# A change to a kernel

A Trainium2 kernel in raw Bass. Each change is traced through the code before it is run; then its result is given, and at the end why.

## The inputs

From the reference program:

~~~python
D_MODEL = 1024
BATCH = 1
SEQ = 512
DEPTH = 2
DEC_BATCH = 1
DEC_SEQ = 64
PAST_LEN = 512
CHUNK = 64
NORM_EPS = 1e-6
GLA_HEADS = 4
GLA_DV = D_MODEL // 2 // GLA_HEADS
GLA_DK = GLA_DV // 2
GLA_K = GLA_HEADS * GLA_DK
GLA_V = GLA_HEADS * GLA_DV
GLA_LR = 16
GLA_GATE_NORMALIZER = 16.0
RWKV_N = 64
RWKV_C = D_MODEL // 2
RWKV_HEADS = RWKV_C // RWKV_N
RWKV_W_LR = 64
RWKV_A_LR = 64
RWKV_G_LR = 128
RWKV_GN_EPS = 64e-5
GLA_COLS = 2 * GLA_K + 2 * GLA_V + GLA_LR
RWKV_COLS = 3 * RWKV_C + RWKV_W_LR + RWKV_A_LR + RWKV_G_LR
IN_COLS = GLA_COLS + RWKV_COLS
MIX_WIDTH = GLA_V + RWKV_C
D_FF = 2816
CONV_W = 3
kernel_name = 'hymba_gla_rwkv7_convffn_stream_step'
_drawn_inputs = setup_inputs
def setup_inputs(seed: int = 0) -> dict:
    key = jax.random.key(seed)
    ks = jax.random.split(key, 30)
    f32 = jnp.float32
    def nrm(k, shape, s):
        return jax.random.normal(k, shape, f32) * s
    return {
        'x_prompt': nrm(ks[0], (BATCH, SEQ, D_MODEL), 1.0),
        'x_sample': nrm(ks[1], (DEC_BATCH, DEC_SEQ, D_MODEL), 1.0),
        'state_gla': nrm(ks[2], (DEPTH, DEC_BATCH, GLA_HEADS, GLA_DK, GLA_DV), 0.1),
        'state_rwkv': nrm(ks[3], (DEPTH, DEC_BATCH, RWKV_HEADS, RWKV_N, RWKV_N), 0.1),
        'state_rwkv_shift': nrm(ks[4], (DEPTH, DEC_BATCH, RWKV_COLS), 1.0),
        'cache_ffn_conv': nrm(ks[5], (DEPTH, DEC_BATCH, CONV_W - 1, D_FF), 1.0),
        'norm_mix': 1.0 + nrm(ks[6], (DEPTH, D_MODEL), 0.02),
        'w_in': nrm(ks[7], (DEPTH, D_MODEL, IN_COLS), D_MODEL ** -0.5),
        'gla_gate_w2': nrm(ks[8], (DEPTH, GLA_LR, GLA_K), GLA_LR ** -0.5),
        'gla_gate_b': nrm(ks[9], (DEPTH, GLA_K), 0.1),
        'gla_norm_w': 1.0 + nrm(ks[10], (DEPTH, GLA_DV), 0.02),
        'rwkv_mu': jax.random.uniform(ks[11], (DEPTH, RWKV_COLS), f32),
        'rwkv_w0': nrm(ks[12], (DEPTH, RWKV_C), 0.5),
        'rwkv_w2': nrm(ks[13], (DEPTH, RWKV_W_LR, RWKV_C), 0.1),
        'rwkv_a0': nrm(ks[14], (DEPTH, RWKV_C), 0.1),
        'rwkv_a2': nrm(ks[15], (DEPTH, RWKV_A_LR, RWKV_C), 0.1),
        'rwkv_g2': nrm(ks[16], (DEPTH, RWKV_G_LR, RWKV_C), RWKV_G_LR ** -0.5),
        'rwkv_k_k': 0.85 + nrm(ks[17], (DEPTH, RWKV_C), 0.05),
        'rwkv_k_a': 1.0 + nrm(ks[18], (DEPTH, RWKV_C), 0.05),
        'rwkv_r_k': nrm(ks[19], (DEPTH, RWKV_HEADS, RWKV_N), 0.1),
        'rwkv_ln_w': 1.0 + nrm(ks[20], (DEPTH, RWKV_C), 0.02),
        'rwkv_ln_b': nrm(ks[21], (DEPTH, RWKV_C), 0.01),
        'w_out': nrm(ks[22], (DEPTH, MIX_WIDTH, D_MODEL), MIX_WIDTH ** -0.5),
        'norm_ffn': 1.0 + nrm(ks[23], (DEPTH, D_MODEL), 0.02),
        'ffn_w_up': nrm(ks[24], (DEPTH, D_MODEL, 2 * D_FF), D_MODEL ** -0.5),
        'ffn_conv_w': nrm(ks[25], (DEPTH, CONV_W, D_FF), CONV_W ** -0.5),
        'ffn_conv_b': nrm(ks[26], (DEPTH, D_FF), 0.01),
        'ffn_w_down': nrm(ks[27], (DEPTH, D_FF, D_MODEL), D_FF ** -0.5),
        'norm_final': 1.0 + nrm(ks[28], (D_MODEL,), 0.02),
    }
def setup_inputs(seed=0):
    import zlib
    import numpy as np
    out = dict(_drawn_inputs(seed))
    spreads = {}
    factors = {'gla_norm_w': 4.079,
     'rwkv_k_k': 14.052,
     'rwkv_ln_w': 5.299,
     'rwkv_ln_b': 21.455,
     'ffn_conv_b': 6.909,
     'norm_final': 7.498}
    for name, (base, spread) in spreads.items():
        noise = np.random.default_rng([zlib.crc32(name.encode()), seed]).standard_normal(out[name].shape)
        drawn = base * np.exp(spread * noise) if base else spread * noise
        out[name] = __import__('jax').numpy.asarray(drawn.astype(out[name].dtype))
    for name, factor in factors.items():
        out[name] = (out[name] * factor).astype(out[name].dtype)
    return out
~~~

## The kernel

This version passes the check below. Parts that the changes do not touch are left out, as marked.

~~~python
from contextlib import ExitStack
import concourse.bass as bass
from concourse import mybir
F32 = mybir.dt.float32
F32R = mybir.dt.float32r
BF16 = mybir.dt.bfloat16
ALU = mybir.AluOpType
ACT = mybir.ActivationFunctionType
P = 128
D = 1024
SEQ = 512
DEC = 64
DEPTH = 2
TOK = SEQ + DEC
C = 64
HT = TOK // 2
NCH = TOK // C
KT = D // P
GH, GDV = 4, 128
GDK = 64
GK, GV = GH * GDK, GH * GDV
RC, RN = 512, 64
NP = RC // P
GLA_COLS = 2 * GK + 2 * GV + 16
RWKV_COLS = 3 * RC + 256
IN_COLS = GLA_COLS + RWKV_COLS
RT = RWKV_COLS // P
GT = (2 * GK + 2 * GV) // P
LR_AT = 96
F = 2816
HALVES = 2
FT = F // P // HALVES
CP = C + 1
EPS = 1e-6
GN_EPS = 64e-5
KAPPA = 0.6065306597126334
LN2 = 0.6931471805599453
ROWS_A, ROWS_B = {}, {}
# ... lines 39 to 44 left out
NA = _n
# ... lines 46 to 49 left out
NB = _n
PAIRS = dict(rwkv=0, gla=RT // 2, out=RT // 2 + GT // 2, ffn=RT // 2 + GT // 2 + KT // 2)
FFN_PAIRS = FT + KT // 2
PAIRS_OF_LAYER = PAIRS["ffn"] + HALVES * FFN_PAIRS
N_ROWS = 17
A_TANH, A_W, A_A, A_SQ, A_LN, A_GE, N_PRE_ACT = 1, 3, 7, 11, 15, 23, 26
D_ZERO, D_KK, D_MAX, D_ABS, N_PRE_DVE = 2, 3, 11, 32, 38
N_PRE_PE = 14
F_STEPS = 9
R_STEPS = 4
N_CONSTS = 46
def turn(s, l, pair, after_lowrank=True):
    if s == 0:
        return l * (PAIRS_OF_LAYER + 1) + pair + (1 if after_lowrank else 0)
    return l * PAIRS_OF_LAYER + pair
PE_C = ["g_scores", "g_tok", "gramA", "gramB", "g_out", "g_state", "tokA", "tokB",
        "D2A", "D2B", "D4A", "T2A", "D4B", "T2B", "D8A", "T4A", "D8B", "T4B",
        "D16A", "T8A", "D16B", "T8B", "T16A", "T16B",
        "ZA", "ZB", "Z1A", "Z1B", "Z2A", "Z2B", "UA", "UB", "YA", "SA", "YB", "SB", "bonus"]
AC_C = ["P", "Pinv", "Eg", "Ei", "g_tok", "g_even", "g_odd", "tokA", "tokB", "D2A", "D2B",
        "D4A", "D4B", "D8A", "D8B", "D16A", "D16B", "ZA", "ZB", "Z1A", "Z1B", "UA", "UB", "YA", "YB"]
DV_C = ["qe", "ke", "at", "bt", "kt", "g_scores", "DA", "EA", "TA", "QA", "KA", "XA",
        "DB", "EB", "TB", "QB", "KB", "XB",
        "Sg0", "Sg1", "T2A", "T2B", "T4A", "T4B", "T8A", "T8B", "T16A", "T16B", "Z2A", "Z2B",
        "StA", "StB", "bonus", "gate"]
PO_C = ["rt", "vs", "vgs", "kd", "bh", "kh", "stp", "rk1", "rk"]
PE_P = ["ymean", "orms", "yvar"]
AC_P = ["osq", "ysq", "yln", "oln", "rstd"]
DV_P = ["yc", "yn", "on", "ybonus", "y"]
PO_P = ["yw", "yb", "o"]
def program(nc, x_prompt, x_sample, state_gla, state_rwkv, state_rwkv_shift, cache_ffn_conv,
# ... lines 81 to 84 left out
    with ExitStack() as ctx:
        def sb(name, shape, dt=F32, scope=ctx):
            return scope.enter_context(nc.sbuf_tensor(name, shape, dt))
        def sem(name):
            return ctx.enter_context(nc.semaphore(name))
# ... lines 90 to 96 left out
        m_si = sb("m_si", [P, P])
# ... lines 98 to 112 left out
        raw = [sb(f"raw{s}", [P, FT * P]) for s in range(2)]
        whi = [sb(f"whi{s}", [P, FT * P], F32R) for s in range(2)]
        wlo = [sb(f"wlo{s}", [P, FT * P], F32R) for s in range(2)]
        T = [sb(f"T{i}", [P, 580]) for i in range(4)]
# ... lines 117 to 120 left out
        taken = 0
        def cut(shape):
            nonlocal taken
            sizes, n = shape[1:], 1
            for size in sizes:
                n *= size
            piece = work[:, taken:taken + n]
            taken += n
            assert taken <= 2 * KT * TOK
            names = "abcd"[:len(sizes)]
            return piece.rearrange(f"p ({' '.join(names)}) -> p {' '.join(names)}",
                                   **dict(zip(names[1:], sizes[1:])))
        Pp = cut([P, NP, CP])
        Pinv = cut([P, NP, C])
        AR = cut([P, NP, 2 * C])
        Bt = cut([P, NP, C])
        Kt = cut([P, NP, C])
        Bh = cut([P, NP, C])
        Kh = cut([P, NP, C])
        Vs = cut([P, NP, C])
        StP = cut([P, NP, C])
        rk = cut([P, NP, C])
        QM = cut([P, NP, C])
        KM = cut([P, NP, 2 * C])
        Et = cut([P, NP, C])
        DE = [cut([P, 2, 2, 2, P]) for _ in range(2)]
# ... lines 147 to 151 left out
        Sg = cut([P, 2, GDV])
        Eg = cut([P, 2, C])
        Ei = cut([P, 2, C])
        qe = cut([P, 2, C])
        ke = cut([P, 2, C])
        kd = cut([P, 2, C])
        Vgs = cut([P, GH, C])
        scm = cut([P, 2, C])
        gtok = cut([P, 2 * GDV + 2 * C])
        Och = cut([P, GH, C])
        Yc = T[0][:, 0:NP * C].rearrange("p (a b) -> p a b", b=C)
        On = T[0][:, NP * C:2 * NP * C].rearrange("p (a b) -> p a b", b=C)
        SQ = T[1][:, 0:2 * NP * C]
        SQy = T[1][:, 0:NP * C].rearrange("p (a b) -> p a b", b=C)
        SQo = T[1][:, NP * C:2 * NP * C].rearrange("p (a b) -> p a b", b=C)
        BV = T[2][:, 0:NP * C].rearrange("p (a b) -> p a b", b=C)
# ... lines 168 to 184 left out
        R = sb("R", [P, RT, TOK])
        KK = sb("KK", [P, NP, TOK])
        KA = sb("KA", [P, NP, TOK])
        cum = sb("cum", [P, NP, NCH * CP])
        G = sb("G", [P, GT, TOK])
# ... lines 190 to 192 left out
        PS = [ctx.enter_context(nc.psum_tensor(f"ps{i}", [P, 1024], F32)) for i in range(4)]
        def bank(b):
            return PS[b // 2][:, 512 * (b % 2):512 * (b % 2) + 512]
        pq = [bank(0), bank(2)]
        tt = [bank(1), bank(3)]
        gm, oE, oO, stat = bank(4), bank(5), bank(6), bank(7)
        nsum = PS[2]
        def acc(t):
            return t.rearrange("p (b t) -> p b t", t=512)[:, :, 0:HT]
        def by_half(ap):
            return ap.rearrange("p (b t) -> p b t", t=HT)
        def pair3(ap, n=C):
            return ap.rearrange("p (a b) -> p a b", b=n)
        def pcol(name, j=0, n=1):
            at, _ = ROWS_A[name] if name in ROWS_A else (NA + ROWS_B[name][0], 0)
            return par[:, at + j:at + j + n]
# ... lines 209 to 236 left out
        pe_c, ac_c, dv_c, po_c = sem("pe_c"), sem("ac_c"), sem("dv_c"), sem("po_c")
        pe_p, ac_p, dv_p, po_p = sem("pe_p"), sem("ac_p"), sem("dv_p"), sem("po_p")
        m_hi = sem("m_hi")
        m_lo = sem("m_lo")
        up_pad = sem("up_pad")
        f_dve, f_gelu, f_hi = sem("f_dve"), sem("f_gelu"), sem("f_hi")
        kept = sem("kept")
        waited = sem("waited")
        states_out = sem("states_out")
        rows_turned, rows_copied = sem("rows_turned"), sem("rows_copied")
# ... lines 247 to 249 left out
        def apart(engine):
            engine.sem_inc(waited)
        block = ctx.enter_context(nc.Block())
        NORMS = 2
        BLOCKS = [(0, DEC)] + [(DEC + P * b, P) for b in range(SEQ // P)]
        @block.sync
        def _(sp):
            sp.dma_start(xin[0:DEC, 0, :], x_sample[0]).then_inc(x_loaded, 16)
            sp.dma_start(xin[:, 1:5, :], x_prompt[0].rearrange("(b p) d -> p b d", p=P)).then_inc(x_loaded, 16)
            with sp.Fori(0, DEPTH) as l:
                def rows(name, src):
                    t, o, n = (rows_a, *ROWS_A[name]) if name in ROWS_A else (rows_b, *ROWS_B[name])
                    sp.dma_start(t[o:o + n, :], src).then_inc(rows_loaded, 16)
                sp.wait_ge(par_turned, l)
                rows("norm_mix", norm_mix[l].rearrange("(k p) -> k p", p=P))
# ... lines 265 to 277 left out
                def load(s, k, dst, src):
                    sp.wait_ge(w_lo[s], k)
                    sp.dma_start(dst, src).then_inc(w_loaded[s], 16)
                def in_tile(s, k, col):
                    load(s, k, raw[s][:, 0:KT * P].rearrange("p (k m) -> p k m", m=P),
                         w_in[l].rearrange("(k p) c -> p k c", p=P)[:, :, bass.ds(col, P)])
# ... lines 284 to 320 left out
        def _(po):
            e = nc.gpsimd
            n = 0
            def const(ins):
                nonlocal n
                n += 1
                ins.then_inc(consts, 1)
                po.wait_ge(consts, n)
            def keep(out, pattern, base, mult):
                const(e.affine_select(out=out, in_=out, compare_op=ALU.is_ge, fill=0.0, base=base,
                                      pattern=pattern, channel_multiplier=mult))
# ... lines 332 to 361 left out
            def split(s, k, width):
                po.wait_ge(w_hi[s], k + 1)
                e.tensor_tensor(wlo[s][:, 0:width], raw[s][:, 0:width], whi[s][:, 0:width].bitcast(F32),
                                ALU.subtract).then_inc(w_lo[s], 1)
            assert n == N_CONSTS, n
            with po.Fori(0, DEPTH) as l:
# ... lines 368 to 374 left out
                for s in range(2):
                    split(s, turn(s, l, PAIRS["out"]), KT * P)
                def after(i, cc):
                    m = l * NCH + i
                    po.wait_ge(dv_p, m * len(DV_P) + DV_P.index("yn") + 1)
                    e.tensor_tensor(Yc, Yc, pcol("ln_w", 0, NP).unsqueeze(2).broadcast_to([P, NP, C]), ALU.mult)\
                     .then_inc(po_p, 1)
                    po.wait_ge(po_p, m * len(PO_P) + 1)
                    e.tensor_tensor(Yc, Yc, pcol("ln_b", 0, NP).unsqueeze(2).broadcast_to([P, NP, C]), ALU.add)\
                     .then_inc(po_p, 1)
                    po.wait_ge(dv_p, m * len(DV_P) + DV_P.index("on") + 1)
                    e.tensor_tensor(G[:, 4:8, cc], On, G[:, 8:12, cc], ALU.mult).then_inc(po_p, 1)
                def chunk(i, first):
                    n = l * NCH + i
                    cc = bass.ds(i * C, C)
                    def mine(name):
                        po.wait_ge(po_c, n * len(PO_C) + PO_C.index(name) + 1)
                    def act(name):
                        po.wait_ge(ac_c, n * len(AC_C) + AC_C.index(name) + 1)
                    def dve(name):
                        po.wait_ge(dv_c, n * len(DV_C) + DV_C.index(name) + 1)
                    if not first:
                        po.wait_ge(pe_c, (n - 1) * len(PE_C) + PE_C.index("YB") + 1)
# ... lines 398 to 401 left out
                    act("P")
                    e.tensor_tensor(AR[:, :, C:2 * C], R[:, 0:4, cc], Pp[:, :, 1:CP], ALU.mult).then_inc(po_c, 1)
                    e.tensor_copy(Vs[:, :, :], R[:, 8:12, cc]).then_inc(po_c, 1)
                    e.tensor_copy(Vgs[:, :, :], G[:, 4:8, cc]).then_inc(po_c, 1)
                    dve("ke")
                    act("Eg")
                    e.tensor_tensor(kd[:, :, :], ke[:, :, :], Eg[:, :, C - 1:C].broadcast_to([P, 2, C]), ALU.mult)\
                     .then_inc(po_c, 1)
                    last = Pp[:, :, C:CP].broadcast_to([P, NP, C])
                    dve("bt")
                    e.tensor_tensor(Bh[:, :, :], Bt[:, :, :], last, ALU.mult).then_inc(po_c, 1)
                    dve("kt")
                    e.tensor_tensor(Kh[:, :, :], Kt[:, :, :], last, ALU.mult).then_inc(po_c, 1)
                    if not first:
                        po.wait_ge(dv_c, (n - 1) * len(DV_C) + DV_C.index("StB") + 1)
                        po.wait_ge(st_dve, l * 3 + 3)
                    e.tensor_tensor(StP[:, :, :], St[:, :, :], last, ALU.mult).then_inc(po_c, 1)
                    if not first:
                        po.wait_ge(pe_c, (n - 1) * len(PE_C) + PE_C.index("bonus") + 1)
                    e.tensor_tensor(rk[:, :, :], R[:, 0:4, cc], R[:, 4:8, cc], ALU.mult).then_inc(po_c, 1)
                    mine("rk1")
                    e.tensor_tensor(rk[:, :, :], rk[:, :, :], r_k64[:, :].unsqueeze(2).broadcast_to([P, NP, C]),
                                    ALU.mult).then_inc(po_c, 1)
                chunk(0, True)
                with po.Fori(1, NCH) as i:
# ... lines 427 to 440 left out
        def _(pe):
            e = nc.tensor
            def both(out, lhsT, rhs, start, stop):
                e.matmul(acc(out)[:, 0], lhsT, rhs[:, 0:HT], start=start, stop=stop)
                return e.matmul(acc(out)[:, 1], lhsT, rhs[:, HT:TOK], start=start, stop=stop)
            def turned(out, src, one, h):
                if h.start == 0:
                    return e.transpose(out, src, one)
                return e.matmul(out, src, one, start=True, stop=True)
            def passes(s, hi, lo, kt, kts):
                wh = whi[s][:, kt * P:(kt + 1) * P]
                wl = wlo[s][:, kt * P:(kt + 1) * P]
                for lhsT, rhs, a, z in ((wh, hi[:, kt], kt == 0, False), (wh, lo[:, kt], False, False),
                                        (wl, hi[:, kt], False, kt == kts - 1)):
                    mm = both(PS[s], lhsT, rhs, a, z)
                return mm
            def first_pair(l, pair, after_lowrank, ready, count):
                for s in range(2):
                    k = turn(s, l, pair, after_lowrank)
                    pe.wait_ge(w_lo[s], k + 1)
                    pe.wait_ge(psum_free[s], k)
                for kt in range(KT):
                    pe.wait_ge(ready, count + kt + 1)
                    for s in range(2):
                        mm = passes(s, xh, xl, kt, KT)
                        if kt == KT - 1:
                            mm.then_inc(tile_done[s], 1)
            def dense(s, k, hi, lo, kts):
                pe.wait_ge(w_lo[s], k + 1)
                pe.wait_ge(psum_free[s], k)
                for kt in range(kts):
                    mm = passes(s, hi, lo, kt, kts)
                mm.then_inc(tile_done[s], 1)
# ... lines 474 to 481 left out
            def norm_sum(c):
                pe.wait_ge(n_acc, (c + 1) * (KT + 1))
                both(nsum, mean128[:, :], nacc, True, True).then_inc(n_sum, 1)
            with pe.Fori(0, DEPTH) as l:
# ... lines 486 to 526 left out
                def turn_state(src):
                    for p in range(NP):
                        for hp in range(2):
                            h = slice(64 * hp, 64 * hp + 64)
                            mm = turned(stat[h, p * C:(p + 1) * C], src[h, p, :], ident2[h, :], h)
                    mm.then_inc(st_pe, 1)
# ... lines 533 to 539 left out
                def after_a(i):
                    m = l * NCH + i
                    pe.wait_ge(ac_c, m * len(AC_C) + AC_C.index("YB") + 1)
                    pe.wait_ge(dv_c, m * len(DV_C) + DV_C.index("gate") + 1)
                    e.matmul(stat[:, 0:NP * C], mean64[:, :], Ych[:, :, :].rearrange("p a b -> p (a b)"),
                             start=True, stop=True).then_inc(pe_p, 1)
                    pe.wait_ge(ac_p, m * len(AC_P) + AC_P.index("osq") + 1)
                    e.matmul(oE[:, NP * C:2 * NP * C], mean128[:, :], SQ[:, NP * C:2 * NP * C],
                             start=True, stop=True).then_inc(pe_p, 1)
                def after_b(i):
                    m = l * NCH + i
                    pe.wait_ge(ac_p, m * len(AC_P) + AC_P.index("ysq") + 1)
                    e.matmul(oE[:, 0:NP * C], mean64[:, :], SQ[:, 0:NP * C], start=True, stop=True)\
                     .then_inc(pe_p, 1)
                def chunk(i, first):
                    n = l * NCH + i
                    def act(name, m=n):
                        pe.wait_ge(ac_c, m * len(AC_C) + AC_C.index(name) + 1)
                        apart(pe)
                    def dve(name, m=n):
                        pe.wait_ge(dv_c, m * len(DV_C) + DV_C.index(name) + 1)
                        apart(pe)
                    def pool(name, m=n):
                        pe.wait_ge(po_c, m * len(PO_C) + PO_C.index(name) + 1)
                        apart(pe)
                    def heads(X):
                        for q in range(2):
                            for hp in range(2):
                                yield 2 * X + q, slice(64 * hp, 64 * hp + 64), q
# ... lines 569 to 571 left out
                    for q in range(2):
                        for hp in range(2):
                            h = slice(64 * hp, 64 * hp + 64)
                            mm = e.matmul(gm[h, q * C:(q + 1) * C], ke[h, q, :], qe[h, q, :], start=True, stop=True)
                    mm.then_inc(pe_c, 1)
                    pool("kd")
                    for q in range(2):
# ... lines 579 to 582 left out
                    mm.then_inc(pe_c, 1)
                    if not first:
                        after_b(i - 1)
                    dve("kt")
                    pool("rt")
                    for X in range(2):
                        for p, h, q in heads(X):
                            e.matmul(pq[X][h, q * P:(q + 1) * P], Bt[h, p, :], AR[h, p, :], start=True, stop=True)
                            e.matmul(pq[X][h, 256 + q * P:256 + (q + 1) * P], Kt[h, p, :], AR[h, p, :],
                                     start=True, stop=True)
                            mm = e.matmul(tt[X][h, q * C:(q + 1) * C], AR[h, p, 0:C], Bt[h, p, :],
                                          start=True, stop=True)
                        mm.then_inc(pe_c, 1)
                    dve("g_scores")
                    act("g_tok")
                    if not first:
                        pe.wait_ge(ac_p, (n - 1) * len(AC_P) + AC_P.index("oln") + 1)
                    for q in range(2):
                        for hp, o in ((0, oE), (1, oO)):
                            h = slice(64 * hp, 64 * hp + 64)
                            e.matmul(o[:, q * C:(q + 1) * C], gtok[h, q * GDV:(q + 1) * GDV], scm[h, q, :],
                                     start=True, stop=False)
                            mm = e.matmul(o[:, q * C:(q + 1) * C], Sg[h, q, :], qe[h, q, :], start=False, stop=True)
                    mm.then_inc(pe_c, 1)
                    for q in range(2):
                        for hp in range(2):
                            h = slice(64 * hp, 64 * hp + 64)
                            mm = e.matmul(gm[h, q * GDV:(q + 1) * GDV],
                                          gtok[h, 2 * GDV + q * C:2 * GDV + (q + 1) * C],
                                          gtok[h, q * GDV:(q + 1) * GDV], start=True, stop=True)
                    mm.then_inc(pe_c, 1)
                    pool("kh")
                    for X, N in ((0, "A"), (1, "B")):
                        dve("X" + N)
                        for a, src in enumerate((Bh, Kh, Vs)):
# ... lines 618 to 620 left out
                        mm.then_inc(pe_c, 1)
                    def square(out, X, src, both_ways=True):
                        for q in range(2):
                            mm = e.matmul(out[:, q * P:(q + 1) * P], src[:, X, 1, q], src[:, X, 0, q],
                                          start=True, stop=True)
                            if both_ways:
                                mm = e.matmul(out[:, (2 + q) * P:(3 + q) * P], src[:, X, 0, q], src[:, X, 1, q],
                                              start=True, stop=True)
                        mm.then_inc(pe_c, 1)
# ... lines 630 to 661 left out
                    def solve(X, out, src):
                        for p, h, q in heads(X):
                            mm = e.matmul(out[h, q * C:(q + 1) * C], Tt[h, X, q, h.start:h.stop], src[h, p, :],
                                          start=True, stop=True)
                        mm.then_inc(pe_c, 1)
# ... lines 667 to 742 left out
        def _(ac):
            e = nc.scalar
            def norm(c):
                ac.wait_ge(n_sum, c + 1)
                e.activation(by_half(nln[:, :]), acc(nsum), ACT.Ln, scale=1.0 / KT, bias=scal[:, 0:1])\
                 .then_inc(n_rs, 1)
                ac.wait_ge(n_rs, 2 * c + 1)
                e.activation(nrs[:, :], nln[:, :], ACT.Exp, scale=-0.5).then_inc(n_rs, 1)
            def split(s, k, width=KT * P):
                ac.wait_ge(w_loaded[s], 16 * k + 16)
                e.activation(whi[s][:, 0:width], raw[s][:, 0:width], ACT.Copy).then_inc(w_hi[s], 1)
            def tile(s, k, width=KT * P):
                ac.wait_ge(tile_done[s], k + 1)
                if width:
                    split(s, k + 1, width)
            def norm_hi(c):
                for k in range(KT):
                    ac.wait_ge(n_t, c * KT + k + 1)
                    e.activation(xh[:, k, :], nt[k % 2][:, :], ACT.Copy).then_inc(n_hi, 1)
# ... lines 762 to 768 left out
                def step_(it, next_width):
                    for s in range(2):
                        tile(s, turn(s, l, pair + it), next_width)
                        if c is None:
                            continue
                        ac.wait_ge(psum_free[s], turn(s, l, pair + it) + 1)
                        ac.wait_ge(n_acc, c * (KT + 1) + 2 * it + s)
                        e.activation(nsq[s], x[:, bass.ds(2 * it + s, 1), :].squeeze(1), ACT.Square).then_inc(n_sq, 1)
# ... lines 777 to 780 left out
            with ac.Fori(0, DEPTH) as l:
# ... lines 782 to 802 left out
                for p in range(NP):
                    ac.wait_ge(pre_pe, l * N_PRE_PE + NP + p + 1)
                    e.activation(KA[:, p, :], PS[p][:, 0:TOK], ACT.Sigmoid, bias=pcol("a0", p)).then_inc(pre_act, 1)
                for p in range(NP):
                    ac.wait_ge(pre_dve, l * N_PRE_DVE + D_KK + p)
# ... lines 808 to 833 left out
                ac.wait_ge(pre_dve, (l + 1) * N_PRE_DVE)
                def after_a(i):
                    m = l * NCH + i
                    ac.wait_ge(ac_c, m * len(AC_C) + AC_C.index("g_odd") + 1)
                    e.activation(SQo, Och[:, :, :], ACT.Square).then_inc(ac_p, 1)
                    ac.wait_ge(dv_p, m * len(DV_P) + DV_P.index("yc") + 1)
                    e.activation(SQy, Yc, ACT.Square).then_inc(ac_p, 1)
                def after_b(i):
                    m = l * NCH + i
                    ac.wait_ge(pe_p, m * len(PE_P) + PE_P.index("yvar") + 1)
                    e.activation(SQ[:, 0:NP * C], oE[:, 0:NP * C], ACT.Ln, bias=scal[:, 2:3]).then_inc(ac_p, 1)
                    e.activation(SQ[:, NP * C:], oE[:, NP * C:2 * NP * C], ACT.Ln, bias=scal[:, 0:1]).then_inc(ac_p, 1)
                    ac.wait_ge(ac_p, m * len(AC_P) + AC_P.index("oln") + 1)
                    e.activation(SQ, SQ, ACT.Exp, scale=-0.5).then_inc(ac_p, 1)
                def chunk(i, first):
                    n = l * NCH + i
                    pc = bass.ds(i * CP, CP)
                    def pe(name):
                        ac.wait_ge(pe_c, n * len(PE_C) + PE_C.index(name) + 1)
                    def copy(out, in_):
                        e.activation(out, in_, ACT.Copy).then_inc(ac_c, 1)
                    if not first:
                        ac.wait_ge(po_c, n * len(PO_C))
                    else:
                        ac.wait_ge(st_dve, l * 3 + 1)
                    e.activation(Pp[:, :, :], cum[:, :, pc], ACT.Exp, scale=-KAPPA).then_inc(ac_c, 1)
                    if not first:
                        ac.wait_ge(dv_c, (n - 1) * len(DV_C) + DV_C.index("kt") + 1)
                    e.activation(Pinv[:, :, :], cum[:, :, bass.ds(i * CP + 1, C)], ACT.Exp, scale=KAPPA).then_inc(ac_c, 1)
                    if not first:
                        ac.wait_ge(dv_c, (n - 1) * len(DV_C) + DV_C.index("Sg1") + 1)
                    e.activation(Eg[:, :, :], cg[:, :, bass.ds(i * CP + 1, C)], ACT.Exp, scale=1.0 / 16).then_inc(ac_c, 1)
                    e.activation(Ei[:, :, :], cg[:, :, bass.ds(i * CP + 1, C)], ACT.Exp, scale=-1.0 / 16).then_inc(ac_c, 1)
                    if not first:
                        after_a(i - 1)
# ... lines 869 to 872 left out
                    pe("g_out")
                    if not first:
                        ac.wait_ge(dv_p, (n - 1) * len(DV_P) + DV_P.index("on") + 1)
                    o4 = Och[:, :, :].rearrange("p (q h) t -> p q h t", h=2)
                    copy(o4[:, :, 0, :], pair3(oE[:, 0:2 * C]))
                    copy(o4[:, :, 1, :], pair3(oO[:, 0:2 * C]))
                    for X, N in ((0, "A"), (1, "B")):
                        pe("tok" + N)
                        copy(tok[:, X].rearrange("p a q t -> p (a q t)"), pq[X][:, 0:6 * C])
                    for k in (2, 4, 8, 16):
                        for X, N in ((0, "A"), (1, "B")):
# ... lines 884 to 886 left out
                            if k == 4:
                                ac.wait_ge(dv_c, n * len(DV_C) + DV_C.index("T" + N) + 1)
                            elif k > 4:
                                pe(f"T{k // 4}{N}")
                            copy(dst[:, X, 0:both_ways].rearrange("p d q t -> p (d q t)"),
                                 (tt if k == 2 else pq)[X][:, 0:both_ways * 2 * P])
                    def own(t, X):
                        return t[:, 2 * X:2 * X + 2, :].rearrange("p q t -> p (q t)")
# ... lines 895 to 906 left out
                def store_states(c, gla, rwkv):
                    ac.wait_ge(kept, l * 4 + c)
                    for hp in range(2):
                        h = slice(64 * hp, 64 * hp + 64)
                        ac.dma_start(gla[l, 0].rearrange("(q h) d v -> h d q v", h=2)[hp], SgO[h])\
                          .then_inc(states_out, 16)
                        ac.dma_start(rwkv[l, 0].rearrange("(q h) v k -> h v q k", h=2)[hp], StT[h])\
                          .then_inc(states_out, 16)
# ... lines 915 to 932 left out
                def widen_tile(h, it, next_width):
                    t = (l * HALVES + h) * FT + it
                    tile(0, turn(0, l, PAIRS["ffn"] + h * FFN_PAIRS + it), next_width)
                    ac.wait_ge(f_dve, t * F_STEPS)
                    e.activation(up[:, 2:2 + DEC], PS[0][:, 0:DEC], ACT.Copy)
                    e.activation(up[:, 4 + DEC:4 + HT], PS[0][:, DEC:HT], ACT.Copy)
                    e.activation(up[:, 4 + HT:4 + TOK], acc(PS[0])[:, 1], ACT.Copy).then_inc(psum_free[0], 1)
                    ac.wait_ge(f_dve, t * F_STEPS + 6)
                    e.activation(gl[:, :], cv[:, :], ACT.Gelu).then_inc(f_gelu, 1)
                    tile(1, turn(1, l, PAIRS["ffn"] + h * FFN_PAIRS + it), next_width)
                    ac.wait_ge(psum_free[1], turn(1, l, PAIRS["ffn"] + h * FFN_PAIRS + it) + 1)
                    e.activation(HH(it), hf[:, :], ACT.Copy).then_inc(f_hi, 1)
                def HH(it):
                    return hh[:, it, :] if isinstance(it, int) else hh[:, bass.ds(it, 1), :].squeeze(1)
# ... lines 947 to 979 left out
        def _(dv):
# ... lines 981 to 988 left out
                def normed(k):
                    if k >= 2:
                        dv.wait_ge(n_lo, c * KT + k - 1)
                    e.scalar_tensor_tensor(out=nt[k % 2][:, :], in0=x[:, k, :], scalar=pcol(name, k),
                                           in1=nrs[:, :], op0=ALU.mult, op1=ALU.mult).then_inc(n_t, 1)
# ... lines 994 to 1000 left out
            def clear_squares():
                e.memset(nacc, 0.0).then_inc(n_acc, 1)
            def add_square(c, k, s):
                dv.wait_ge(n_sq, c * KT + k + 1)
                dv.wait_ge(n_acc, c * (KT + 1) + k + 1)
                e.tensor_tensor(nacc, nacc, nsq[s], ALU.add).then_inc(n_acc, 1)
# ... lines 1007 to 1009 left out
            with dv.Fori(0, DEPTH) as l:
# ... lines 1011 to 1035 left out
                def step(ins):
                    nonlocal done
                    done += 1
                    ins.then_inc(pre_dve, 1)
                def mine():
                    dv.wait_ge(pre_dve, b + done)
# ... lines 1042 to 1081 left out
                dv.wait_ge(st_pe, l * 3 + 1)
                e.tensor_copy(St[:, :, :], pair3(stat[:, 0:NP * C])).then_inc(st_dve, 1)
                dv.wait_ge(states_loaded, (l + 1) * 64)
                for s in range(2):
                    dv.wait_ge(psum_free[s], turn(s, l, PAIRS["out"]))
                def after_a(i):
                    m = l * NCH + i
                    dv.wait_ge(pe_p, m * len(PE_P) + PE_P.index("ymean") + 1)
                    e.scalar_tensor_tensor(out=Yc, in0=pair3(stat[:, 0:NP * C]), scalar=-1.0, in1=Ych[:, :, :],
                                           op0=ALU.mult, op1=ALU.add).then_inc(dv_p, 1)
                def after_b(i):
                    m = l * NCH + i
                    dv.wait_ge(ac_p, m * len(AC_P) + AC_P.index("rstd") + 1)
                    dv.wait_ge(po_p, m * len(PO_P))
                    e.tensor_tensor(Yc, Yc, SQy, ALU.mult).then_inc(dv_p, 1)
                    e.scalar_tensor_tensor(out=On, in0=Och[:, :, :], scalar=pcol("gla_w"), in1=SQo,
                                           op0=ALU.mult, op1=ALU.mult).then_inc(dv_p, 1)
                def after_c(i, cc):
                    m = l * NCH + i
                    dv.wait_ge(po_p, m * len(PO_P) + PO_P.index("yb") + 1)
                    e.tensor_tensor(Yc, Yc, BV, ALU.add).then_inc(dv_p, 1)
                    dv.wait_ge(dv_p, m * len(DV_P) + DV_P.index("ybonus") + 1)
                    e.tensor_tensor(R[:, 0:4, cc], Yc, Gt, ALU.mult).then_inc(dv_p, 1)
                def chunk(i, first):
                    n = l * NCH + i
                    cc = bass.ds(i * C, C)
                    def pe(name):
                        dv.wait_ge(pe_c, n * len(PE_C) + PE_C.index(name) + 1)
                    def act(name):
                        dv.wait_ge(ac_c, n * len(AC_C) + AC_C.index(name) + 1)
                    def mine(name):
                        dv.wait_ge(dv_c, n * len(DV_C) + DV_C.index(name) + 1)
                    def before(sem_, order, name):
                        if not first:
                            dv.wait_ge(sem_, (n - 1) * len(order) + order.index(name) + 1)
                    if not first:
                        after_a(i - 1)
                    act("Ei")
                    e.scalar_tensor_tensor(out=qe[:, :, :], in0=G[:, 0:2, cc], scalar=0.125, in1=Eg[:, :, :],
                                           op0=ALU.mult, op1=ALU.mult).then_inc(dv_c, 1)
                    before(po_c, PO_C, "kd")
                    e.tensor_tensor(ke[:, :, :], G[:, 2:4, cc], Ei[:, :, :], ALU.mult).then_inc(dv_c, 1)
                    before(pe_c, PE_C, "YB")
                    e.scalar_tensor_tensor(out=AR[:, :, 0:C], in0=KK[:, :, cc], scalar=-1.0, in1=Pp[:, :, 0:C],
                                           op0=ALU.mult, op1=ALU.mult).then_inc(dv_c, 1)
                    before(po_c, PO_C, "kh")
                    e.tensor_tensor(Bt[:, :, :], KA[:, :, cc], Pinv[:, :, :], ALU.mult).then_inc(dv_c, 1)
                    e.tensor_tensor(Kt[:, :, :], R[:, 4:8, cc], Pinv[:, :, :], ALU.mult).then_inc(dv_c, 1)
                    pe("g_scores")
                    e.tensor_tensor(scm[:, :, :], pair3(gm[:, 0:2 * C]),
                                    m_si[:, C:2 * C].unsqueeze(1).broadcast_to([P, 2, C]), ALU.mult).then_inc(dv_c, 1)
                    if not first:
                        after_b(i - 1)
                    for X, N in ((0, "A"), (1, "B")):
# ... lines 1136 to 1139 left out
                        for src, m, d in ((pair3(tt[X][:, 0:2 * C]), m_bd, 0), (gB[:, :, 0:C], m_be, 1)):
                            e.tensor_tensor(DE[0][:, X, d].rearrange("p q (h t) -> p q h t", t=C),
                                            src.unsqueeze(2).broadcast_to(four),
                                            pair3(m[:, :]).unsqueeze(1).broadcast_to(four), ALU.mult).then_inc(dv_c, 1)
                        mine("E" + N)
                        e.tensor_tensor(Tt[:, X], DE[0][:, X, 1], ident[:, :].unsqueeze(1).broadcast_to([P, 2, P]),
                                        ALU.add).then_inc(dv_c, 1)
                        e.tensor_tensor(QM[:, pp, :], gB[:, :, C:2 * C],
                                        m_si[:, C:2 * C].unsqueeze(1).broadcast_to([P, 2, C]), ALU.mult).then_inc(dv_c, 1)
                        e.tensor_tensor(KM[:, pp, :], gK,
                                        m_si[:, :].unsqueeze(1).broadcast_to([P, 2, P]), ALU.mult).then_inc(dv_c, 1)
                        e.tensor_tensor(Et[:, pp, :], gB[:, :, 0:C],
                                        m_et[:, :].unsqueeze(1).broadcast_to([P, 2, C]), ALU.mult).then_inc(dv_c, 1)
                    if not first:
                        after_c(i - 1, bass.ds((i - 1) * C, C))
                    pe("g_state")
                    for q in range(2):
                        e.scalar_tensor_tensor(out=Sg[:, q, :], in0=Sg[:, q, :], scalar=Eg[:, q, C - 1:C],
                                               in1=gm[:, q * GDV:(q + 1) * GDV], op0=ALU.mult, op1=ALU.add)\
                         .then_inc(dv_c, 1)
                    for k in (2, 4, 8, 16):
                        for X, N in ((0, "A"), (1, "B")):
                            pe(f"T{k}{N}")
                            mine("T" + N if k == 2 else f"T{k // 2}{N}")
                            e.tensor_tensor(Tt[:, X], Tt[:, X], pair3(tt[X][:, 0:2 * P], P), ALU.add).then_inc(dv_c, 1)
                    for X, N in ((0, "A"), (1, "B")):
                        pe("Z2" + N)
# ... lines 1167 to 1177 left out
                def keep_states(c, i):
                    dv.wait_ge(st_pe, l * 3 + c)
                    dv.wait_ge(dv_c, (l * NCH + i + 1) * len(DV_C))
                    e.tensor_copy(SgO, Sg[:, :, :]).then_inc(kept, 1)
                    e.tensor_copy(StT, pair3(stat[:, 0:NP * C])).then_inc(kept, 1)
# ... lines 1183 to 1201 left out
                def add_tiles(pair, c=None):
                    if c is not None:
                        clear_squares()
                    with dv.Fori(0, KT // 2) as it:
                        for s in range(2):
                            xt = x[:, bass.ds(2 * it + s, 1), :].squeeze(1)
                            dv.wait_ge(tile_done[s], turn(s, l, pair + it) + 1)
                            e.tensor_tensor(by_half(xt), by_half(xt), acc(PS[s]), ALU.add).then_inc(psum_free[s], 1)
                            if c is not None:
                                add_square(c, 2 * it + s, s)
# ... lines 1212 to 1215 left out
                FF = F // P
# ... lines 1217 to 1221 left out
                        def mine(c):
                            dv.wait_ge(f_dve, q + c)
# ... lines 1224 to 1258 left out
_INS = ["x_prompt", "x_sample", "state_gla", "state_rwkv", "state_rwkv_shift", "cache_ffn_conv",
# ... lines 1260 to 1262 left out
_STATES = [(DEPTH, 1, GH, GDK, GDV), (DEPTH, 1, RC // RN, RN, RN), (DEPTH, 1, RWKV_COLS), (DEPTH, 1, 2, F)]
_OUTS = [(1, SEQ, D), (1, DEC, D)] + _STATES + _STATES
def kernel(**inputs):
# ... lines 1266 to 1270 left out
    for name in _INS:
        a = np.ascontiguousarray(inputs[name])
        arrays[f"in_{name}"] = a
        args.append(nc.dram_tensor(f"in_{name}", a.shape, mybir.dt.from_np(a.dtype), kind="ExternalInput").ap())
    for i, shape in enumerate(_OUTS):
        args.append(nc.dram_tensor(f"out_{i}", shape, F32, kind="ExternalOutput").ap())
# ... lines 1277 to 1280 left out
~~~

## The check

Each version is built for the chip and then run in the instruction-level simulator with its race detector on. The run must end, and the outputs must be finite and agree with the reference within bounds. A version can fail by a data race, a semaphore race, a deadlock, NaN or inf, wrong values, a read of memory that it has not written, or a refusal by the build. The simulator fills memory that was never written with NaN and refuses most reads of bytes that still belong to an earlier tile.

## Change 1, to the kernel above

~~~diff
--- before.py
+++ after.py
@@ -66,13 +66,13 @@
         "D2A", "D2B", "D4A", "T2A", "D4B", "T2B", "D8A", "T4A", "D8B", "T4B",
         "D16A", "T8A", "D16B", "T8B", "T16A", "T16B",
         "ZA", "ZB", "Z1A", "Z1B", "Z2A", "Z2B", "UA", "UB", "YA", "SA", "YB", "SB", "bonus"]
-AC_C = ["P", "Pinv", "Eg", "Ei", "g_tok", "g_even", "g_odd", "tokA", "tokB", "D2A", "D2B",
+AC_C = ["P", "Pinv", "Eg", "Ei", "g_tok", "g_o", "tokA", "tokB", "D2A", "D2B",
         "D4A", "D4B", "D8A", "D8B", "D16A", "D16B", "ZA", "ZB", "Z1A", "Z1B", "UA", "UB", "YA", "YB"]
-DV_C = ["qe", "ke", "at", "bt", "kt", "g_scores", "DA", "EA", "TA", "QA", "KA", "XA",
+DV_C = ["qe0", "qe1", "ke", "at", "bt0", "bt1", "kt0", "kt1", "g_scores0", "g_scores1", "DA", "EA", "TA", "QA", "KA", "XA",
         "DB", "EB", "TB", "QB", "KB", "XB",
         "Sg0", "Sg1", "T2A", "T2B", "T4A", "T4B", "T8A", "T8B", "T16A", "T16B", "Z2A", "Z2B",
         "StA", "StB", "bonus", "gate"]
-PO_C = ["rt", "vs", "vgs", "kd", "bh", "kh", "stp", "rk1", "rk"]
+PO_C = ["rt", "vs", "vgs", "kd", "bh0", "bh1", "kh0", "kh1", "stp", "rk1", "rk"]
 PE_P = ["ymean", "orms", "yvar"]
 AC_P = ["osq", "ysq", "yln", "oln", "rstd"]
 DV_P = ["yc", "yn", "on", "ybonus", "y"]
@@ -133,13 +133,11 @@
         Pp = cut([P, NP, CP])
         Pinv = cut([P, NP, C])
         AR = cut([P, NP, 2 * C])
-        Bt = cut([P, NP, C])
-        Kt = cut([P, NP, C])
+        Bt = cut([P, NP, P])
+        Kt = cut([P, NP, P])
         Bh = cut([P, NP, C])
         Kh = cut([P, NP, C])
         Vs = cut([P, NP, C])
-        StP = cut([P, NP, C])
-        rk = cut([P, NP, C])
         QM = cut([P, NP, C])
         KM = cut([P, NP, 2 * C])
         Et = cut([P, NP, C])
@@ -152,13 +150,15 @@
         Sg = cut([P, 2, GDV])
         Eg = cut([P, 2, C])
         Ei = cut([P, 2, C])
-        qe = cut([P, 2, C])
+        qe = cut([P, 2, P])
         ke = cut([P, 2, C])
         kd = cut([P, 2, C])
         Vgs = cut([P, GH, C])
-        scm = cut([P, 2, C])
         gtok = cut([P, 2 * GDV + 2 * C])
         Och = cut([P, GH, C])
+        StP = raw[0][:, KT * P:KT * P + NP * C].rearrange("p (a b) -> p a b", b=C)
+        rk = raw[1][:, KT * P:KT * P + NP * C].rearrange("p (a b) -> p a b", b=C)
+        scm = T[3][:, NP * C:2 * NP * C].rearrange("p (a b) -> p a b", b=P)
         Yc = T[0][:, 0:NP * C].rearrange("p (a b) -> p a b", b=C)
         On = T[0][:, NP * C:2 * NP * C].rearrange("p (a b) -> p a b", b=C)
         SQ = T[1][:, 0:2 * NP * C]
@@ -240,6 +240,7 @@
         m_lo = sem("m_lo")
         up_pad = sem("up_pad")
         f_dve, f_gelu, f_hi = sem("f_dve"), sem("f_gelu"), sem("f_hi")
+        cleared = sem("cleared")
         kept = sem("kept")
         waited = sem("waited")
         states_out = sem("states_out")
@@ -408,10 +409,15 @@
                     e.tensor_tensor(kd[:, :, :], ke[:, :, :], Eg[:, :, C - 1:C].broadcast_to([P, 2, C]), ALU.mult)\
                      .then_inc(po_c, 1)
                     last = Pp[:, :, C:CP].broadcast_to([P, NP, C])
-                    dve("bt")
-                    e.tensor_tensor(Bh[:, :, :], Bt[:, :, :], last, ALU.mult).then_inc(po_c, 1)
-                    dve("kt")
-                    e.tensor_tensor(Kh[:, :, :], Kt[:, :, :], last, ALU.mult).then_inc(po_c, 1)
+                    before = "kd"
+                    for dst, src, name in ((Bh, Bt, "bt1"), (Kh, Kt, "kt1")):
+                        dve(name)
+                        for hp in range(2):
+                            h = slice(64 * hp, 64 * hp + 64)
+                            mine(before)
+                            before = PO_C[PO_C.index(before) + 1]
+                            e.tensor_tensor(dst[h, :, :], src[h, :, h], last[h], ALU.mult).then_inc(po_c, 1)
+                    mine(before)
                     if not first:
                         po.wait_ge(dv_c, (n - 1) * len(DV_C) + DV_C.index("StB") + 1)
                         po.wait_ge(st_dve, l * 3 + 3)
@@ -572,7 +578,7 @@
                     for q in range(2):
                         for hp in range(2):
                             h = slice(64 * hp, 64 * hp + 64)
-                            mm = e.matmul(gm[h, q * C:(q + 1) * C], ke[h, q, :], qe[h, q, :], start=True, stop=True)
+                            mm = e.matmul(gm[h, q * C:(q + 1) * C], ke[h, q, :], qe[h, q, h], start=True, stop=True)
                     mm.then_inc(pe_c, 1)
                     pool("kd")
                     for q in range(2):
@@ -583,26 +589,26 @@
                     mm.then_inc(pe_c, 1)
                     if not first:
                         after_b(i - 1)
-                    dve("kt")
+                    dve("kt1")
                     pool("rt")
                     for X in range(2):
+                        for q in range(2):
+                            p = 2 * X + q
+                            e.matmul(pq[X][:, q * P:(q + 1) * P], Bt[:, p, :], AR[:, p, :], start=True, stop=True)
+                            e.matmul(pq[X][:, 256 + q * P:256 + (q + 1) * P], Kt[:, p, :], AR[:, p, :],
+                                     start=True, stop=True)
                         for p, h, q in heads(X):
-                            e.matmul(pq[X][h, q * P:(q + 1) * P], Bt[h, p, :], AR[h, p, :], start=True, stop=True)
-                            e.matmul(pq[X][h, 256 + q * P:256 + (q + 1) * P], Kt[h, p, :], AR[h, p, :],
-                                     start=True, stop=True)
-                            mm = e.matmul(tt[X][h, q * C:(q + 1) * C], AR[h, p, 0:C], Bt[h, p, :],
+                            mm = e.matmul(tt[X][h, q * C:(q + 1) * C], AR[h, p, 0:C], Bt[h, p, h],
                                           start=True, stop=True)
                         mm.then_inc(pe_c, 1)
-                    dve("g_scores")
+                    dve("g_scores1")
                     act("g_tok")
                     if not first:
                         pe.wait_ge(ac_p, (n - 1) * len(AC_P) + AC_P.index("oln") + 1)
                     for q in range(2):
-                        for hp, o in ((0, oE), (1, oO)):
-                            h = slice(64 * hp, 64 * hp + 64)
-                            e.matmul(o[:, q * C:(q + 1) * C], gtok[h, q * GDV:(q + 1) * GDV], scm[h, q, :],
-                                     start=True, stop=False)
-                            mm = e.matmul(o[:, q * C:(q + 1) * C], Sg[h, q, :], qe[h, q, :], start=False, stop=True)
+                        o = oE[:, q * P:(q + 1) * P]
+                        e.matmul(o, gtok[:, q * GDV:(q + 1) * GDV], scm[:, q, :], start=True, stop=False)
+                        mm = e.matmul(o, Sg[:, q, :], qe[:, q, :], start=False, stop=True)
                     mm.then_inc(pe_c, 1)
                     for q in range(2):
                         for hp in range(2):
@@ -611,7 +617,7 @@
                                           gtok[h, 2 * GDV + q * C:2 * GDV + (q + 1) * C],
                                           gtok[h, q * GDV:(q + 1) * GDV], start=True, stop=True)
                     mm.then_inc(pe_c, 1)
-                    pool("kh")
+                    pool("kh1")
                     for X, N in ((0, "A"), (1, "B")):
                         dve("X" + N)
                         for a, src in enumerate((Bh, Kh, Vs)):
@@ -834,7 +840,7 @@
                 ac.wait_ge(pre_dve, (l + 1) * N_PRE_DVE)
                 def after_a(i):
                     m = l * NCH + i
-                    ac.wait_ge(ac_c, m * len(AC_C) + AC_C.index("g_odd") + 1)
+                    ac.wait_ge(ac_c, m * len(AC_C) + AC_C.index("g_o") + 1)
                     e.activation(SQo, Och[:, :, :], ACT.Square).then_inc(ac_p, 1)
                     ac.wait_ge(dv_p, m * len(DV_P) + DV_P.index("yc") + 1)
                     e.activation(SQy, Yc, ACT.Square).then_inc(ac_p, 1)
@@ -858,7 +864,7 @@
                         ac.wait_ge(st_dve, l * 3 + 1)
                     e.activation(Pp[:, :, :], cum[:, :, pc], ACT.Exp, scale=-KAPPA).then_inc(ac_c, 1)
                     if not first:
-                        ac.wait_ge(dv_c, (n - 1) * len(DV_C) + DV_C.index("kt") + 1)
+                        ac.wait_ge(dv_c, (n - 1) * len(DV_C) + DV_C.index("kt1") + 1)
                     e.activation(Pinv[:, :, :], cum[:, :, bass.ds(i * CP + 1, C)], ACT.Exp, scale=KAPPA).then_inc(ac_c, 1)
                     if not first:
                         ac.wait_ge(dv_c, (n - 1) * len(DV_C) + DV_C.index("Sg1") + 1)
@@ -873,9 +879,7 @@
                     pe("g_out")
                     if not first:
                         ac.wait_ge(dv_p, (n - 1) * len(DV_P) + DV_P.index("on") + 1)
-                    o4 = Och[:, :, :].rearrange("p (q h) t -> p q h t", h=2)
-                    copy(o4[:, :, 0, :], pair3(oE[:, 0:2 * C]))
-                    copy(o4[:, :, 1, :], pair3(oO[:, 0:2 * C]))
+                    copy(Och[:, :, :], pair3(oE[:, 0:GH * C]))
                     for X, N in ((0, "A"), (1, "B")):
                         pe("tok" + N)
                         copy(tok[:, X].rearrange("p a q t -> p (a q t)"), pq[X][:, 0:6 * C])
@@ -1084,6 +1088,9 @@
                 dv.wait_ge(states_loaded, (l + 1) * 64)
                 for s in range(2):
                     dv.wait_ge(psum_free[s], turn(s, l, PAIRS["out"]))
+                for block_diagonal in (Bt, Kt, qe, scm):
+                    e.memset(block_diagonal[:, :, :], 0.0).then_inc(cleared, 1)
+                dv.wait_ge(cleared, (l + 1) * 4)
                 def after_a(i):
                     m = l * NCH + i
                     dv.wait_ge(pe_p, m * len(PE_P) + PE_P.index("ymean") + 1)
@@ -1117,19 +1124,24 @@
                     if not first:
                         after_a(i - 1)
                     act("Ei")
-                    e.scalar_tensor_tensor(out=qe[:, :, :], in0=G[:, 0:2, cc], scalar=0.125, in1=Eg[:, :, :],
-                                           op0=ALU.mult, op1=ALU.mult).then_inc(dv_c, 1)
+                    halves = (slice(0, C), slice(C, 2 * C))
+                    for h in halves:
+                        e.scalar_tensor_tensor(out=qe[h, :, h], in0=G[h, 0:2, cc], scalar=0.125, in1=Eg[h, :, :],
+                                               op0=ALU.mult, op1=ALU.mult).then_inc(dv_c, 1)
                     before(po_c, PO_C, "kd")
                     e.tensor_tensor(ke[:, :, :], G[:, 2:4, cc], Ei[:, :, :], ALU.mult).then_inc(dv_c, 1)
                     before(pe_c, PE_C, "YB")
                     e.scalar_tensor_tensor(out=AR[:, :, 0:C], in0=KK[:, :, cc], scalar=-1.0, in1=Pp[:, :, 0:C],
                                            op0=ALU.mult, op1=ALU.mult).then_inc(dv_c, 1)
-                    before(po_c, PO_C, "kh")
-                    e.tensor_tensor(Bt[:, :, :], KA[:, :, cc], Pinv[:, :, :], ALU.mult).then_inc(dv_c, 1)
-                    e.tensor_tensor(Kt[:, :, :], R[:, 4:8, cc], Pinv[:, :, :], ALU.mult).then_inc(dv_c, 1)
+                    before(po_c, PO_C, "kh1")
+                    for dst, src in ((Bt, KA), (Kt, R[:, 4:8])):
+                        for h in halves:
+                            e.tensor_tensor(dst[h, :, h], src[h, :, cc], Pinv[h, :, :], ALU.mult).then_inc(dv_c, 1)
                     pe("g_scores")
-                    e.tensor_tensor(scm[:, :, :], pair3(gm[:, 0:2 * C]),
-                                    m_si[:, C:2 * C].unsqueeze(1).broadcast_to([P, 2, C]), ALU.mult).then_inc(dv_c, 1)
+                    for h in halves:
+                        e.tensor_tensor(scm[h, :, h], pair3(gm[h, 0:2 * C]),
+                                        m_si[h, C:2 * C].unsqueeze(1).broadcast_to([C, 2, C]), ALU.mult)\
+                         .then_inc(dv_c, 1)
                     if not first:
                         after_b(i - 1)
                     for X, N in ((0, "A"), (1, "B")):
~~~

### Trace

1. The hunks in order.
- Name tables: AC_C merges `g_even`/`g_odd` into `g_o`. DV_C splits `qe`, `bt`, `kt`, `g_scores` in two. PO_C splits `bh`, `kh`.
- Buffers: `Bt`, `Kt`, `qe` widen to block-diagonal form. `StP` moves to `raw[0]`, `rk` to `raw[1]`, `scm` to `T[3]`.
- New semaphore `cleared`.
- Pool: `Bh` and `Kh` are made in two partition halves.
- PE: scores read `qe[h, q, h]`; the gram matmuls use K=128; `g_out` goes wholly to `oE`.
- ACT: one copy of `oE[:, 0:GH * C]`; renamed waits.
- DVE: four memsets per layer; half-partition writes to `qe`, `Bt`, `Kt`, `scm`.

2. Space in `work`. Bt and Kt each go from 4·64=256 to 4·128=512 elements, and qe from 128 to 256, so growth is 256+256+128=640. Removed are StP 256, rk 256 and scm 128, also 640. The total against `taken <= 2 * KT * TOK` is unchanged. The raw views cover columns 1024 to 1280 of FT·P=1408. The scm view covers columns 256 to 512 of 580, which gives [P, 2, 128]. All shapes divide.

3. Semaphore counts. DVE increments per chunk before the masks: qe0, qe1, ke, at, bt0, bt1, kt0, kt1, g_scores0, g_scores1, which is ten, in the order of the table. ACT gives one increment between g_tok and tokA, matching `g_o`. Pool: with `before = "kd"` the loop waits kd (4) and issues bh0, waits bh0 (5) and issues bh1, waits 6 and issues kh0, waits 7 and issues kh1, then waits 8. The later names stp, rk1, rk stay aligned. Bounds such as `n * len(PO_C)` follow the list. A left-out line naming an old entry would raise at build; none is printed, and no guess is made.

4. Are the zero blocks written before the first PE read? `e.memset(...).then_inc(cleared, 1)` runs four times, then `dv.wait_ge(cleared, (l + 1) * 4)`: 4 in layer 0, 8 in layer 1. The partial DVE writes come after that wait, so overlapping writes are ordered. PE waits on dv_c values raised later than it, through `dve("kt1")` and `dve("g_scores1")`. Later chunks rewrite only diagonal blocks, so the zeros remain through chunk 8 unless an alias intervenes.

5. Is the memset too early for the old contents of `work`? Its base line is left out; the bound 2·KT·TOK suggests the split activations. In-projection matmuls read those. The memset follows `dv.wait_ge(psum_free[s], turn(s, l, PAIRS["out"]))` for both s, and each such increment follows evacuation of a finished pair. It also follows the state transpose through `st_pe` and the state loads. The readers the printed lines give for that storage have finished.

6. Gram arithmetic. For output row m<64, column m of `Bt[:, p, :]` is nonzero only on partitions 0 to 63, so the sum is the former head-0 product; m≥64 gives head 1. Kt is alike. Partitions 64-127 multiply zeros by finite AR values: columns 0:64 come from DVE `at`, covered by kt1, and 64:128 from Pool, covered by `pool("rt")`. `tt` takes `Bt[h, p, h]`, the diagonal block. Each matmul there is its own start/stop, so the clearing of bank bits that the Trainium skill's PSUM page describes costs no open sum.

7. Output arithmetic. For q=0 the pair writes `oE[:, 0:128]`: start, then accumulate. For q=1 the start clears bits for the whole bank, but the q=0 group is already closed and its data is kept. Column block hp receives only partitions h of gtok and Sg, since scm and qe are zero elsewhere. Column order is q, hp, t; the former `(q h)` index of Och is 2q+h. `pair3(oE[:, 0:256])` yields the same order.

8. Does the wider oE region meet the post-processing? `orms` uses columns 256:512 and `yvar` 0:256. For chunk i, `after_b(i - 1)` writes oE before g_out, and g_out waits on `oln` of n−1, the last ACT read of oE. `after_a` writes oE only after `ac_c` YB of its own chunk, later than g_o. Same-bank PE and ACT accesses are thus separated. The Och write still waits for `on` of n−1; SQo waits for g_o.

9. Reuse across chunks. qe: DVE passed `pe("g_state")` in chunk n−1, after g_out in PE order. scm: the rewrite follows `pe("g_scores")` of n, also after the previous g_out, matmuls completing in program order by the tensor-engine page. Bt and Kt: PE readers are covered by `before(pe_c, PE_C, "YB")`, the Pool readers by `before(po_c, PO_C, "kh1")`, and Pool waits each half. Pinv is released by kt1, whose increment follows kt0 on the strict FIFO queue. gm is overwritten by g_state only after g_scores1.

10. Could weight DMA strike StP or rk? Printed in and split-out tiles use columns 0:1024. Width 1408 belongs to down-projection tiles, loaded only after `sp.wait_ge(w_lo[s], k)` for a k deep in the FFN; that count follows Pool, ACT and `tile_done` from PE after all chunks. In the next layer Pool writes StP only after its own later splits of raw, which follow w_loaded and w_hi. Some load lines are left out, including any low-rank load, but a low-rank load precedes the chunks.

11. Could something share `T[3][:, 256:512]`? Yc/On, SQ and BV fill T[0], T[1] and half of T[2]. The definitions of Gt, SgO and StT lie in left-out lines. If SgO or StT sat there, `keep_states` after chunk 0 would break scm's zeros. No printed line places them there, so this stays an unclosed risk. Pre-phase users of T[3] feed DVE results completed before the memset, as far as shown.

12. Operand legality. Half operations begin at partition 0 or 64. In `G[h]` with `Eg[h]`, and in `KA[h]` with `Pinv[h]`, both SBUF inputs start in the same quadrant, so the hang condition of the vector-engine page does not arise. The scm operation has one PSUM input, a [64, 2, 64] shape, and a mask broadcast to `[C, 2, C]`. Pool touches SBUF only. K=128, M=128, N=128 outputs fit one bank. `last[h]` slices only dimension 0 of the broadcast view.

13. No failure follows from the printed lines. The riskiest new access is PE's full-width read of the off-diagonal zeros, above all scm in T[3]; `dv.wait_ge(cleared, (l + 1) * 4)` closes its initialization, while aliases in left-out lines hold the remaining doubt. The forecast is a pass; wrong values from such an alias would be the likeliest alternative.

Verdict before the run: it passes the check (chance of passing: 82 in 100).

### Result

The version passed the check.

## Why change 1 passed

A near version failed with a data race:

~~~text
RaceCondition: Serialization hazard (Pool instruction with Q7 core 4 reading SBUF partitions 64-79 then Pool instruction with Q7 core 0 reading SBUF partitions 64-79): the earlier instruction is Pool instruction #91 and engine Pool is only synchronized with Pool instructions through #85 when the current instruction issues; two Q7 cores both reading, or both writing, the same 16 SBUF partitions at the same time can corrupt data and hang the Pool engine (seen on trn2 hardware). Make the Pool engine wait for the earlier instruction's completion before it issues the current one.
Earlier instruction:
[cut]
~~~

From that version to this one:

~~~diff
--- before.py
+++ after.py
@@ -410,9 +410,13 @@
                      .then_inc(po_c, 1)
                     last = Pp[:, :, C:CP].broadcast_to([P, NP, C])
+                    before = "kd"
                     for dst, src, name in ((Bh, Bt, "bt1"), (Kh, Kt, "kt1")):
                         dve(name)
                         for hp in range(2):
                             h = slice(64 * hp, 64 * hp + 64)
+                            mine(before)
+                            before = PO_C[PO_C.index(before) + 1]
                             e.tensor_tensor(dst[h, :, :], src[h, :, h], last[h], ALU.mult).then_inc(po_c, 1)
+                    mine(before)
                     if not first:
                         po.wait_ge(dv_c, (n - 1) * len(DV_C) + DV_C.index("StB") + 1)
~~~

The fragile place is the Pool code for `Bh` and `Kh`. `kd` runs over all 128 partitions from partition 0, so its Q7 core 4 serves partitions 64-79. The new `hp = 1` instructions start at partition 64, and cores are counted from the operand's start, so core 0 serves 64-79.

The message gives the deciding rule: two cores reading, or both writing, the same 16 partitions at once can corrupt data and hang Pool. The Trainium skill's GPSIMD page supplies the reason: a core starts the next instruction once its own share is done, so program order is no barrier. That page warns of stale reads; the read-read case comes from the message.

The near version kept `dve(name)`, which waits on DVE and says nothing about `kd`'s completion. Pool was synchronized only through #85 while #91 was open. The pair is likely `kd` and the first `hp = 1` product. Here the first `mine(before)` waits for `kd` at count 4 before either half. The final `mine(before)` waits for `kh1` at count 8, before `StP` runs over all partitions again from start 0; its removal alone was not run. In the kernel before the change these products covered all 128 partitions from start 0, so each core kept its own partitions.

On a chip. No chip run of this version is shown, and a pass in the simulator leaves that open.

The trace in hindsight. The forecast was right. It did not rest on the fact the near version exposes. Step 3 counted the waits 4, 5, 6, 7 and 8 correctly, yet used them only for semaphore alignment. Step 12 checked that halves begin at 0 or 64 and that Pool touches SBUF, without asking which Q7 core serves partition 64. Step 13 gave the place of greatest risk to the off-diagonal zeros.

Steps 5, 10 and 11 leaned on left-out lines: the base of `work`, some loads, and the definitions of `SgO` and `StT`. The pass settles, for the simulator, the doubt that an alias of `T[3]` breaks the zeros of `scm`.

To carry over. When a full-width Pool instruction is split into partition ranges with another start, work out which Q7 core serves each 16 partitions in the neighbouring Pool instructions, and check for a wait on Pool's own completion semaphore wherever the start changes on shared partitions.
